# A change to a kernel

A Trainium2 kernel in raw Bass. Each change is traced through the code before it is run; then its result is given, and at the end why.

## The inputs

From the reference program:

~~~python
D_MODEL = 1024
BATCH = 1
SEQ = 1024
DEPTH = 1
N_MEM = 256
D_MIX = D_MODEL
D_RNN = D_MIX // 2
RNN_HEADS = 8
RNN_HEAD_DIM = D_RNN // RNN_HEADS
CONV_WIDTH = 4
LRU_C = 8.0
D_POOL = D_MIX // 4
POOL_WINDOWS = (2, 4, 8, 16)
POOL_GROUPS = len(POOL_WINDOWS)
POOL_GROUP_DIM = D_POOL // POOL_GROUPS
MAX_WINDOW = max(POOL_WINDOWS)
D_XATTN = D_MIX // 4
XATTN_HEADS = 4
XATTN_HEAD_DIM = D_XATTN // XATTN_HEADS
D_IN = 2 * D_RNN + D_POOL + D_XATTN
N_EXPERTS = 32
TOP_K = 4
D_FF = D_MODEL
SWIGLU_ALPHA = 1.702
SWIGLU_LIMIT = 7.0
MOE_BLOCK = 128
RMS_EPS = 1e-6
kernel_name = "hymba_rglru_pool_memxattn_moe"
_drawn_inputs = setup_inputs
def setup_inputs(seed: int = 0) -> dict:
    key = jax.random.key(seed)
    ks = jax.random.split(key, 24)
    f32 = jnp.float32
    L = DEPTH
    def nrm(k, shape, scale):
        return jax.random.normal(k, shape, f32) * scale
    a_c = jax.random.uniform(ks[9], (L, D_RNN), f32, 0.9, 0.999)
    a0 = a_c ** (1.0 / LRU_C)
    lru_lambda = jnp.log(a0) - jnp.log1p(-a0)
    return {
        "x": nrm(ks[0], (BATCH, SEQ, D_MODEL), 1.0),
        "mem": nrm(ks[1], (BATCH, N_MEM, D_MODEL), 1.0),
        "norm_mix_g": 1.0 + nrm(ks[2], (L, D_MODEL), 0.02),
        "w_in": nrm(ks[3], (L, D_MODEL, D_IN), D_MODEL ** -0.5),
        "conv_w": nrm(ks[4], (L, CONV_WIDTH, D_RNN), CONV_WIDTH ** -0.5),
        "conv_b": nrm(ks[5], (L, D_RNN), 0.01),
        "w_rg_a": nrm(ks[6], (L, RNN_HEADS, RNN_HEAD_DIM, RNN_HEAD_DIM), RNN_HEAD_DIM ** -0.5),
        "b_rg_a": nrm(ks[7], (L, D_RNN), 0.01),
        "w_rg_i": nrm(ks[8], (L, RNN_HEADS, RNN_HEAD_DIM, RNN_HEAD_DIM), RNN_HEAD_DIM ** -0.5),
        "b_rg_i": nrm(ks[10], (L, D_RNN), 0.01),
        "lru_lambda": lru_lambda,
        "w_pool": nrm(ks[11], (L, POOL_GROUPS, POOL_GROUP_DIM, POOL_GROUP_DIM), POOL_GROUP_DIM ** -0.5),
        "pool_scale": 1.0 + nrm(ks[12], (L, D_POOL), 0.1),
        "mem_norm_g": 1.0 + nrm(ks[13], (L, D_MODEL), 0.02),
        "w_mem_kv": nrm(ks[14], (L, D_MODEL, 2 * D_XATTN), D_MODEL ** -0.5),
        "w_out": nrm(ks[15], (L, D_MIX, D_MODEL), D_MIX ** -0.5),
        "norm_ffn_g": 1.0 + nrm(ks[16], (L, D_MODEL), 0.02),
        "w_router": nrm(ks[17], (L, D_MODEL, N_EXPERTS), D_MODEL ** -0.5),
        "b_router": nrm(ks[18], (L, N_EXPERTS), 0.01),
        "w_gu": nrm(ks[19], (L, N_EXPERTS, D_MODEL, 2 * D_FF), D_MODEL ** -0.5),
        "b_gu": nrm(ks[20], (L, N_EXPERTS, 2 * D_FF), 0.01),
        "w_down": nrm(ks[21], (L, N_EXPERTS, D_FF, D_MODEL), D_FF ** -0.5),
        "b_down": nrm(ks[22], (L, N_EXPERTS, D_MODEL), 0.01),
        "final_norm_g": 1.0 + nrm(ks[23], (D_MODEL,), 0.02),
    }
def setup_inputs(seed=0):
    import zlib
    import numpy as np
    out = dict(_drawn_inputs(seed))
    spreads = {}
    factors = {'b_rg_a': 52.001,
     'b_rg_i': 31.595,
     'mem_norm_g': 4.605,
     'b_gu': 8.0,
     'b_down': 8.0,
     'final_norm_g': 8.448,
     'b_router': 2.97}
    for name, (base, spread) in spreads.items():
        noise = np.random.default_rng([zlib.crc32(name.encode()), seed]).standard_normal(out[name].shape)
        drawn = base * np.exp(spread * noise) if base else spread * noise
        out[name] = __import__('jax').numpy.asarray(drawn.astype(out[name].dtype))
    for name, factor in factors.items():
        out[name] = (out[name] * factor).astype(out[name].dtype)
    return out
~~~

## The kernel

This version passes the check below. Parts that the changes do not touch are left out, as marked.

~~~python
import concourse.bass as bass
import numpy as np
from concourse import mybir
from contextlib import ExitStack
F32 = mybir.dt.float32
F32R = mybir.dt.float32r
I32 = mybir.dt.int32
U32 = mybir.dt.uint32
ALU = mybir.AluOpType
ACT = mybir.ActivationFunctionType
AX = mybir.AxisListType
P = 128
SEQ, D = 1024, 1024
TT, KT = SEQ // P, D // P
HALF = 512
N_MEM = 256
MT = N_MEM // P
D_RNN, D_POOL, D_XATTN = 512, 256, 256
D_IN = 2 * D_RNN + D_POOL + D_XATTN
RT, PT_ = D_RNN // P, D_POOL // P
CONV = 4
POOL_WINDOWS = (2, 4, 8, 16)
PAD = max(POOL_WINDOWS)
HEADS, HD = 4, 64
E, TOPK = 32, 4
FF = D
EPS = 1e-6
# ... lines 28 to 33 stand in the diff
ROWS = SEQ + DUMP
GU_CH, DN_CH = 4, 2
CH = GU_CH + DN_CH
HALFK = KT // 2
RAW = 4
SPLIT = 6
AHEAD = SPLIT // 2
V_CONVW, V_CONVB, V_BA, V_BI, V_LAM, V_PS, V_GMIX, V_GMEM, V_N = 0, 16, 20, 24, 28, 32, 34, 42, 50
def hold(eng, sem, value, held):
    eng.wait_ge(sem, value)
    eng.sem_inc(held, 1)
def ring_value(item, slots):
    return 16 * (item // slots + 1)
def mixer_phase(nc, dram, scratch, shared):
    ctx = ExitStack()
    with ctx:
        def sb(name, shape, dt=F32):
            return ctx.enter_context(nc.sbuf_tensor(name, shape, dt))
        def sem(name):
            return ctx.enter_context(nc.semaphore(name))
        raw, utab, ps = shared["raw"], shared["utab"], shared["ps"]
        def bank(i, n=1):
            return ps[:, i:i + n, :]
        rows = sb("rows", [P, 3, D])
# ... lines 58 to 71 left out
        h2 = [c_tile(2)[:, 0:D], c_tile(3)]
# ... lines 73 to 111 left out
        ucol = sb("ucol", [P, 12])
# ... lines 113 to 362 left out
        def _(dve):
            steps = [0]
            def link(ins):
                steps[0] += 1
                ins.then_inc(dve_step, 1)
                dve.wait_ge(dve_step, steps[0])
# ... lines 369 to 482 left out
            def o_evac(t):
                dve.wait_ge(o_ready, t + 1)
                V.tensor_copy(mixedT[:, RT + PT_:KT, t * P:(t + 1) * P],
                              bank(2 + t % 2)[:, 0, 0:2 * P].rearrange("p (c t) -> p c t", c=2)).then_inc(o_done, 1)
# ... lines 487 to 491 left out
            def residual(t):
# ... lines 493 to 497 left out
                V.tensor_tensor(x2[t % 2], bank(2 * (t % 2), 2).rearrange("p b n -> p (b n)"), rows[:, item % 3, :],
                                ALU.add).then_inc(x2_done, 1)
            def norm(t):
                i = t % 2
                dve.wait_ge(ss2_done, t + 1)
                V.tensor_scalar(ms2[:, i:i + 1], ss2[:, i:i + 1], 1.0 / D, EPS, ALU.mult, ALU.add).then_inc(ms2_done, 1)
# ... lines 504 to 507 left out
                V.scalar_tensor_tensor(h2[i], x2[i], rs2[:, i:i + 1], g2_row, ALU.mult, ALU.mult).then_inc(h2_done, 1)
            def pick(t):
# ... lines 510 to 517 left out
                V.tensor_reduce(mask[:, :], onehot[:, :, :].rearrange("p j e -> p e j"), AX.X, ALU.add).then_inc(mask_done, 1)
# ... lines 519 to 548 left out
            link(V.tensor_tensor_scan(end, ones[:, 0:E], total, 0.0, ALU.mult, ALU.add))
            expert, b_, row0, two, first_u, left = (ucol[:, i:i + 1] for i in range(6))
            link(V.tensor_scalar(le, end, iota_p[:, 0:1], None, ALU.is_le))
            link(V.tensor_reduce(expert, le, AX.X, ALU.add))
            link(V.tensor_tensor(cnt[:, 4, :], le, total, ALU.mult))
            link(V.tensor_reduce(first_u, cnt[:, 4, :], AX.X, ALU.add))
            link(V.tensor_tensor(b_, iota_p[:, 0:1], first_u, ALU.subtract))
            link(V.tensor_scalar(cnt[:, 5, :], iota_e[:, :], expert, None, ALU.is_equal))
            link(V.tensor_tensor(cnt[:, 6, :], cnt[:, 5, :], rows_of, ALU.mult))
# ... lines 558 to 563 stand in the diff
            link(V.tensor_scalar(ucol[:, 7:8], ucol[:, 7:8], float(UNIT), None, ALU.mult))
            V.tensor_copy(ucol[:, 9:10], end[:, E - 1:E]).then_inc(ucol_done, 1)
            dve.wait_ge(utab_ready, 1)
            link(V.tensor_copy(utab[0:1, :], bank(6)[0:1, 0, :]))
        @block.tensor
        def _(pe):
            T = nc.tensor
            pe.wait_ge(vrows_in, 16 * 8)
            pe.wait_ge(consts, 1)
            T.transpose(bank(0)[:, 0, 0:V_N], vrows[0:V_N, :], ident[0:V_N, 0:V_N]).then_inc(vecT_ready, 1)
            for s in range(NORMED):
# ... lines 575 to 577 left out
                for k in range(KT):
                    last = T.transpose(bank(4 + 2 * (s % 2) + k // 4)[:, 0, (k % 4) * P:(k % 4 + 1) * P],
                                       rows[:, s % 3, k * P:(k + 1) * P], ident[:, :])
                last.then_inc(xT_ready, 1)
            def project(n):
                pe.wait_ge(w_in_in[n % 3], ring_value(n, 3))
                for h in range(2):
# ... lines 585 to 594 left out
                    for k in range(KT):
                        last = T.matmul(bank(2 * (n % 2) + h)[:, 0, :], w_in_sb[:, n % 3, k, :],
                                        xnT[:, k, h * HALF:(h + 1) * HALF], start=(k == 0), stop=(k == KT - 1))
                    last.then_inc(proj_ready, 1)
            def keys_values():
# ... lines 600 to 605 left out
                for m in range(MT):
                    for k in range(KT):
                        last = T.matmul(bank(5)[:, 0, m * D_XATTN:(m + 1) * D_XATTN], memnT[:, k, m * P:(m + 1) * P],
                                        w_kv_sb[:, k, D_XATTN:2 * D_XATTN], start=(k == 0), stop=(k == KT - 1))
                last.then_inc(kv_ready, 1)
            def gates(c):
# ... lines 612 to 617 left out
                for g in range(2):
                    for h in range(2):
                        last = T.matmul(bank(4 + 2 * g + h)[:, 0, :], blockdiag[:, g * RT + c, :],
                                        uc[:, h * HALF:(h + 1) * HALF], start=True, stop=True)
                last.then_inc(gates_ready, 1)
# ... lines 623 to 628 left out
            def pool_map(j):
# ... lines 630 to 632 left out
                for h in range(2):
                    last = T.matmul(bank(4 + 2 * j + h)[:, 0, :], blockdiag[:, 2 * RT + j, :],
                                    m_t[:, h * HALF:(h + 1) * HALF], start=True, stop=True)
                last.then_inc(pool_ready, 1)
# ... lines 637 to 676 left out
            def out_project(t):
# ... lines 678 to 684 left out
                for k in range(KT):
                    for h in range(2):
                        last = T.matmul(bank(2 * (t % 2) + h)[:, 0, :], mixedT[:, k, t * P:(t + 1) * P],
                                        w_out_sb[:, k, h * HALF:(h + 1) * HALF], start=(k == 0), stop=(k == KT - 1))
                last.then_inc(out_ready, 1)
            def route(t):
# ... lines 691 to 695 left out
                for k in range(KT):
                    last = T.transpose(bank(4 + k // 4)[:, 0, (k % 4) * P:(k % 4 + 1) * P],
                                       h2[t % 2][:, k * P:(k + 1) * P], ident[:, :])
                last.then_inc(h2T_ready, 1)
# ... lines 700 to 704 left out
                for k in range(KT):
                    last = T.matmul(bank(6)[:, 0, 0:E], h2T[t % 2][:, k, :], w_r_sb[:, k, :],
                                    start=(k == 0), stop=(k == KT - 1))
                last.then_inc(logits_ready, 1)
            def rank(t):
# ... lines 710 to 714 left out
                T.matmul(bank(7)[:, 0, E:2 * E], ones[:, :], mask[:, :], start=True, stop=True).then_inc(rank_ready, 1)
# ... lines 716 to 724 left out
            for i in range(4):
                last = T.matmul(bank(6)[0:1, 0, i * P:(i + 1) * P], ucol[:, 6 + i:7 + i], ident[:, :], start=True, stop=True)
            last.then_inc(utab_ready, 1)
def load_half(sp, dram, shared, expert, j):
    at = bass.ds(expert, 1) if not isinstance(expert, int) else slice(expert, expert + 1)
    c, h = j // 2, j % 2
    ks = slice(h * HALFK, (h + 1) * HALFK)
    slot, signal = shared["raw"][:, j % RAW, :, :], shared["raw_in"][j % RAW]
    if c < GU_CH:
        w = dram["w_gu"][0, at].rearrange("a (k p) n -> p (a k) n", p=P)
        q = FF // GU_CH
        for g in range(2):
            lo = g * FF + c * q
            sp.dma_start(slot[:, :, g * q:(g + 1) * q], w[:, ks, lo:lo + q]).then_inc(signal, 16)
    else:
        w = dram["w_down"][0, at].rearrange("a (k p) n -> p (a k) n", p=P)
        lo = (c - GU_CH) * HALF
        for g in range(2):
            part = slice(h * HALFK + g * HALFK // 2, h * HALFK + (g + 1) * HALFK // 2)
            sp.dma_start(slot[:, g * HALFK // 2:(g + 1) * HALFK // 2, :], w[:, part, lo:lo + HALF]).then_inc(signal, 16)
def expert_phase(nc, dram, scratch, shared):
    ctx = ExitStack()
    with ctx:
        def sb(name, shape, dt=F32):
            return ctx.enter_context(nc.sbuf_tensor(name, shape, dt))
        def sem(name):
            return ctx.enter_context(nc.semaphore(name))
        raw, utab, ps, raw_in = shared["raw"], shared["utab"], shared["ps"], shared["raw_in"]
# ... lines 753 to 762 stand in the diff
        gu = sb("gu", [P, 2, 2, HALF])
        sg = sb("sg", [P, 2, 2, HALF // 2])
        next_list = sb("next_list", [P, 2, 2], I32)
        this_list = sb("this_list", [P, 2, 2], I32)
        stand_in = sb("stand_in", [1, 2], I32)
        ident = sb("ident2", [P, P])
        hi_done, lo_done, mm_done, acc_free = (sem(n) for n in ("hi_done", "lo_done", "mm_done", "acc_free"))
        gmin_done, sig_done, h_done, pool_step = (sem(n) for n in ("gmin_done", "sig_done2", "h_done", "pool_step2"))
        hT_ready, hT_hi_done, hT_lo_done = (sem(n) for n in ("hT_ready", "hT_hi_done", "hT_lo_done"))
        xT_ready, xT_hi_done, xT_lo_done = (sem(n) for n in ("xT_ready2", "xT_hi_done", "xT_lo_done"))
# ... lines 773 to 783 stand in the diff
            return eng.value_load(utab[0:1, 3 * P:3 * P + 1], min_val=1, max_val=E + TOPK * SEQ // UNIT)
        @block.sync
        def _(sp):
            n = n_units(sp)
            with sp.Fori(0, n) as u:
                expert = unit_value(sp, 0, u, E - 1)
                after = unit_value(sp, 0, u + 1, E - 1)
                for j in range(RAW, RAW + 2 * CH):
# ... lines 792 to 798 left out
        def _(pool):
            G = nc.gpsimd
            n = n_units(pool)
            pool.memset(ident[:, :], 0.0).then_inc(pool_step, 1)
            pool.wait_ge(pool_step, 1)
            pool.affine_select(out=ident[:, :], in_=ident[:, :], compare_op=ALU.not_equal, fill=1.0,
                               base=0, pattern=[[-1, P]], channel_multiplier=1).then_inc(id_done, 1)
            def load_list(dst, row0, signal):
                pool.dma_start(dst[:, :, :], scratch["table"][bass.ds(row0, UNIT), :]
                               .rearrange("(b p) w -> p b w", p=P)).then_inc(signal, 16)
            def gather(two):
# ... lines 810 to 819 stand in the diff
                pool.dma_start(x_rows[0:1, :, :].rearrange("p b n -> p (b n)"), dram["b_gu"][0, bass.ds(expert, 1)])\
                    .then_inc(b_gu_in, 16)
# ... lines 822 to 827 stand in the diff
            first = unit_value(pool, 0, 0, E - 1)
            gate_up_bias(first)
            pool.wait_ge(b_gu_in, 16)
            gate_up_bias_spread()
# ... lines 832 to 845 stand in the diff
                    def swiglu(nb, c=c, par=par):
                        gate, up = gu[:, par, 0:nb, 0:Q], gu[:, par, 0:nb, Q:2 * Q]
                        G.tensor_tensor(gate, gate, sg[:, par, 0:nb, :], ALU.mult).then_inc(pool_step, 1)
                        pool.wait_ge(pool_step, GU_CH * u + c + 2)
                        G.tensor_tensor(up, up, gate, ALU.mult).then_inc(h_done, 1)
                    with pool.If(two > 0):
                        swiglu(2)
                    with pool.Else():
                        swiglu(1)
                    if c == 0:
# ... lines 856 to 859 left out
                        pool.dma_start(y[0:1, 0, :], dram["b_down"][0, bass.ds(expert, 1)]).then_inc(b_dn_in, 16)
                    if c == 1:
                        hold(pool, next_in, 16 * (u + 2), held["pool"])
                        hold(pool, xT_ready, KT // 2 * (u + 1), held["pool"])
                        gather(two_next)
                        hold(pool, b_dn_in, 16 * (u + 1), held["pool"])
                        G.partition_broadcast(b_dn_row[:, :], y[0:1, 0, :]).then_inc(b_dn_done, 1)
                hold(pool, xT_ready, KT // 2 * (u + 2), held["pool"])
                gate_up_bias(expert_next)
# ... lines 869 to 878 stand in the diff
                    out=scratch["acc"], out_offset=bass.IndirectOffsetOnAxis(ap=this_list[:, 0, 0:1], axis=0),
                    in_=y[:, 0, :], in_offset=None, compute_op=ALU.add).then_inc(added, 16)
            hold(pool, added, 32 * n + 32, held["pool"])
            hold(pool, x_in, 32 * (n + 1), held["pool"])
            hold(pool, next_in, 16 * (n + 1), held["pool"])
        @block.scalar
        def _(act):
            n = n_units(act)
            def split_hi(j):
# ... lines 888 to 914 stand in the diff
                        up = gu[:, c % 2, 0:nb, Q:2 * Q]
                        nc.scalar.activation(sg[:, c % 2, 0:nb, :], gu[:, c % 2, 0:nb, 0:Q], ACT.Sigmoid,
                                             scale=SWIGLU_ALPHA).then_inc(sig_done, 1)
                        act.wait_ge(gmin_done, 2 * (GU_CH * u + c) + 2)
                        nc.scalar.activation(up, up, ACT.Copy, bias=1.0).then_inc(sig_done, 1)
                    with act.If(two > 0):
                        for_nb(2)
                    with act.Else():
                        for_nb(1)
# ... lines 924 to 931 stand in the diff
                    with act.Else():
                        for_nb(1)
                def gate_y(c):
                    i = c - GU_CH
                    hold(act, y_biased, DN_CH * u + i + 1, held["act"])
                    cols = slice(i * HALF, (i + 1) * HALF)
                    gates = this_list[:, :, 1].bitcast(F32)
                    hold(act, this_in, 16 * (u + 1), held["act"])
                    with act.If(two > 0):
                        nc.scalar.activation(y[:, 1, cols], y[:, 1, cols], ACT.Copy, scale=gates[:, 1:2])
# ... lines 942 to 1001 stand in the diff
                        if c >= 2:
                            hold(dve, hT_ready, GU_CH * u + c - 1, held["dve"])
                        bias = b_gu_row[:, :, c * Q:(c + 1) * Q]
                        dst = lambda nb: gu[:, c % 2, 0:nb, :]
                    else:
                        if c == GU_CH:
                            hold(dve, b_dn_done, u + 1, held["dve"])
                            hold(dve, added, 32 * u + 32, held["dve"])
# ... lines 1010 to 1058 stand in the diff
            n = n_units(pe)
            def transpose_x(base, two, after_unit, groups=range(KT // 2)):
                for g in groups:
                    if g >= 2 or after_unit:
                        pe.wait_ge(xT_lo_done, base + g - 1)
                    def block_of(b, g=g):
                        for j in range(2):
                            last = T.transpose(ps[:, 6 + g % 2, (2 * j + b) * P:(2 * j + b + 1) * P],
                                               x_rows[:, b, (2 * g + j) * P:(2 * g + j + 1) * P], ident[:, :])
                        return last
                    with pe.If(two > 0):
                        block_of(1)
# ... lines 1071 to 1098 stand in the diff
                    if c >= 2:
                        pe.wait_ge(hT_lo_done, GU_CH * u + c - 1 + 1)
                    else:
                        pe.wait_ge(hT_lo_done, GU_CH * u + 1)
                    def block_of(b):
                        for j in range(2):
                            last = T.transpose(ps[:, 4 + c % 2, (2 * j + b) * P:(2 * j + b + 1) * P],
                                               gu[:, c % 2, b, Q + j * P:Q + (j + 1) * P], ident[:, :])
                        return last
# ... lines 1108 to 1136 stand in the diff
        def sb(name, shape, dt=F32):
            return ctx.enter_context(nc.sbuf_tensor(name, shape, dt))
        def sem(name):
            return ctx.enter_context(nc.semaphore(name))
        acc = sb("acc_sb", [P, TT, D])
        square = sb("square", [P, D])
        gain = sb("gain", [P, D])
        stat = sb("stat", [P, 4, TT])
        acc_in = [sem(f"acc_in{t}") for t in range(TT)]
        gain_in, ssq, msq, root, inv, normed, out_done = (
            sem(n) for n in ("gain_in", "ssq", "msq", "root", "inv", "normed", "out_done"))
        block = ctx.enter_context(nc.Block("final"))
        @block.sync
        def _(sp):
            for t in range(TT):
                sp.dma_start(acc[:, t, :], scratch["acc"][t * P:(t + 1) * P, :]).then_inc(acc_in[t], 16)
            for t in range(TT):
                sp.wait_ge(normed, t + 1)
                sp.dma_start(out[0, t * P:(t + 1) * P, :], acc[:, t, :]).then_inc(out_done, 16)
            sp.wait_ge(out_done, 16 * TT)
        @block.scalar
        def _(act):
            act.dma_start(gain[:, :], dram["final_norm_g"].unsqueeze(0).broadcast_to([P, D])).then_inc(gain_in, 16)
            for t in range(TT):
# ... lines 1161 to 1163 left out
                nc.scalar.activation(square[:, :], acc[:, t, :], ACT.Square, accum_out=stat[:, 0, t:t + 1]).then_inc(ssq, 1)
# ... lines 1165 to 1167 left out
        def _(dve):
            V = nc.vector
            for t in range(TT):
                dve.wait_ge(ssq, t + 1)
                V.tensor_scalar(stat[:, 1, t:t + 1], stat[:, 0, t:t + 1], 1.0 / D, EPS, ALU.mult, ALU.add).then_inc(msq, 1)
# ... lines 1173 to 1179 left out
def hymba_moe_kernel(nc, dram, out):
    scratch = {
        "h2": nc.dram_tensor("h2_rows", (ROWS, D), F32, kind="Internal").ap(),
        "acc": nc.dram_tensor("acc_rows", (ROWS, D), F32, kind="Internal").ap(),
        "table": nc.dram_tensor("token_lists", (E * CAP, 2), I32, kind="Internal").ap(),
    }
    with ExitStack() as ctx:
        shared = {
            "raw": ctx.enter_context(nc.sbuf_tensor("raw_weights", [P, RAW, HALFK, HALF], F32)),
            "utab": ctx.enter_context(nc.sbuf_tensor("unit_table", [1, 4 * P], I32)),
            "ps": ctx.enter_context(nc.psum_tensor("ps", [P, 8, HALF], F32)),
            "raw_in": [ctx.enter_context(nc.semaphore(f"raw_in{i}")) for i in range(RAW)],
# ... lines 1192 to 1213 left out
~~~

## The check

Each version is built for the chip and then run in the instruction-level simulator with its race detector on. The run must end, and the outputs must be finite and agree with the reference within bounds. A version can fail by a data race, a semaphore race, a deadlock, NaN or inf, wrong values, a read of memory that it has not written, or a refusal by the build. The simulator fills memory that was never written with NaN and refuses most reads of bytes that still belong to an earlier tile.

## Change 1, to the kernel above

~~~diff
--- before.py
+++ after.py
@@ -28,6 +28,7 @@
 LRU_C = 8.0
 SWIGLU_ALPHA, SWIGLU_LIMIT = 1.702, 7.0
 UNIT = 256
+TAIL = P // 2
 CAP = SEQ
 UNITS_PER_E = CAP // UNIT
 DUMP = P
@@ -558,6 +559,7 @@
             link(V.tensor_reduce(left, cnt[:, 6, :], AX.X, ALU.add))
             link(V.scalar_tensor_tensor(left, b_, -float(UNIT), left, ALU.mult, ALU.add))
             link(V.tensor_scalar(ucol[:, 8:9], left, float(P), None, ALU.is_gt))
+            link(V.scalar_tensor_tensor(ucol[:, 8:9], left, float(P + TAIL), ucol[:, 8:9], ALU.is_gt, ALU.add))
             link(V.tensor_scalar(ucol[:, 6:7], expert, float(E - 1), None, ALU.min))
             link(V.scalar_tensor_tensor(row0, expert, float(UNITS_PER_E), b_, ALU.mult, ALU.add))
             link(V.tensor_scalar(ucol[:, 7:8], row0, float(E * UNITS_PER_E - 1), None, ALU.min))
@@ -753,10 +755,8 @@
         w_hi = sb("w_hi", [P, SPLIT, HALFK, HALF], F32R)
         w_lo = sb("w_lo", [P, SPLIT, HALFK, HALF], F32R)
         x_rows = sb("x_rows", [P, 2, D])
-        xT_hi = sb("xT_hi", [P, KT, UNIT], F32R)
-        xT_lo = sb("xT_lo", [P, KT, UNIT], F32R)
-        hT_hi = sb("hT_hi", [P, KT, UNIT], F32R)
-        hT_lo = sb("hT_lo", [P, KT, UNIT], F32R)
+        xT = sb("xT", [P, KT, 4 * P], F32R)
+        hT = sb("hT", [P, KT, 4 * P], F32R)
         y = sb("y", [P, 2, D])
         b_gu_row = sb("b_gu_row", [P, 2, FF])
         b_dn_row = sb("b_dn_row", [P, D])
@@ -773,11 +773,16 @@
         y_biased, y_gated = sem("y_biased"), sem("y_gated")
         b_gu_in, b_dn_in, next_in, this_in, x_in, added = (
             sem(n) for n in ("b_gu_in", "b_dn_in", "next_in", "this_in", "x_in", "added"))
-        id_done = sem("id_done")
+        cleared = sem("cleared")
+        id_done, tail_step = sem("id_done"), sem("tail_step")
         b_gu_done, b_dn_done = sem("b_gu_done"), sem("b_dn_done")
         held = {e: sem(f"held_{e}") for e in ("sp", "pool", "act", "dve", "pe")}
         Q = FF // GU_CH
         block = ctx.enter_context(nc.Block("experts"))
+        def rounded(buf, pair, nb):
+            return buf[:, 2 * pair:2 * pair + 2, :].rearrange("p k (b s t) -> p k b s t", b=2, s=2)[:, :, 0:nb, 0, :]
+        def transposed(bank, nb):
+            return ps[:, bank, :].rearrange("p (k b t) -> p k b t", k=2, b=2)[:, :, 0:nb, :]
         def unit_value(eng, row, u, top):
             return eng.value_load(utab[0:1, bass.ds(u + row * P, 1)], min_val=0, max_val=top)
         def n_units(eng):
@@ -810,10 +815,15 @@
                 pool.indirect_dma_start(
                     out=x_rows[:, 0, :], out_offset=None, in_=scratch["h2"],
                     in_offset=bass.IndirectOffsetOnAxis(ap=next_list[:, 0, 0:1], axis=0)).then_inc(x_in, 16)
+                def second(rows):
+                    pool.indirect_dma_start(
+                        out=x_rows[0:rows, 1, :], out_offset=None, in_=scratch["h2"],
+                        in_offset=bass.IndirectOffsetOnAxis(ap=next_list[0:rows, 1, 0:1], axis=0)).then_inc(x_in, 16)
                 with pool.If(two > 0):
-                    pool.indirect_dma_start(
-                        out=x_rows[:, 1, :], out_offset=None, in_=scratch["h2"],
-                        in_offset=bass.IndirectOffsetOnAxis(ap=next_list[:, 1, 0:1], axis=0)).then_inc(x_in, 16)
+                    with pool.If(two > 1):
+                        second(P)
+                    with pool.Else():
+                        second(TAIL)
                 with pool.Else():
                     pool.dma_start(stand_in[:, :], scratch["table"][0:1, :]).then_inc(x_in, 16)
             def gate_up_bias(expert):
@@ -822,6 +832,9 @@
             def gate_up_bias_spread():
                 G.partition_broadcast(b_gu_row[:, :, :].rearrange("p g f -> p (g f)"),
                                       x_rows[0:1, :, :].rearrange("p b n -> p (b n)")).then_inc(b_gu_done, 1)
+            for buf in (x_rows[TAIL:P, 1, :], y[TAIL:P, 1, :], gu[TAIL:P, :, 1, :]):
+                pool.memset(buf, 0.0).then_inc(cleared, 1)
+            pool.wait_ge(cleared, 3)
             for i in range(2):
                 pool.dma_start(stand_in[:, :], scratch["table"][0:1, :]).then_inc(added, 16)
                 pool.wait_ge(added, 16 * (i + 1))
@@ -832,14 +845,14 @@
             pool.wait_ge(b_gu_done, 1)
             load_list(next_list, unit_value(pool, 1, 0, E * CAP - UNIT), next_in)
             pool.wait_ge(next_in, 16)
-            gather(unit_value(pool, 2, 0, 1))
+            gather(unit_value(pool, 2, 0, 2))
             with pool.Fori(0, n) as u:
                 expert = unit_value(pool, 0, u, E - 1)
                 expert_next = unit_value(pool, 0, u + 1, E - 1)
                 row0 = unit_value(pool, 1, u, E * CAP - UNIT)
                 row0_next = unit_value(pool, 1, u + 1, E * CAP - UNIT)
-                two = unit_value(pool, 2, u, 1)
-                two_next = unit_value(pool, 2, u + 1, 1)
+                two = unit_value(pool, 2, u, 2)
+                two_next = unit_value(pool, 2, u + 1, 2)
                 for c in range(GU_CH):
                     par = c % 2
                     hold(pool, sig_done, 2 * (GU_CH * u + c + 1), held["pool"])
@@ -869,10 +882,15 @@
                 hold(pool, b_gu_in, 16 * (u + 2), held["pool"])
                 gate_up_bias_spread()
                 hold(pool, y_gated, DN_CH * (u + 1), held["pool"])
+                def add_second(rows):
+                    pool.indirect_dma_start(
+                        out=scratch["acc"], out_offset=bass.IndirectOffsetOnAxis(ap=this_list[0:rows, 1, 0:1], axis=0),
+                        in_=y[0:rows, 1, :], in_offset=None, compute_op=ALU.add).then_inc(added, 16)
                 with pool.If(two > 0):
-                    pool.indirect_dma_start(
-                        out=scratch["acc"], out_offset=bass.IndirectOffsetOnAxis(ap=this_list[:, 1, 0:1], axis=0),
-                        in_=y[:, 1, :], in_offset=None, compute_op=ALU.add).then_inc(added, 16)
+                    with pool.If(two > 1):
+                        add_second(P)
+                    with pool.Else():
+                        add_second(TAIL)
                 with pool.Else():
                     pool.dma_start(stand_in[:, :], scratch["table"][0:1, :]).then_inc(added, 16)
                 pool.indirect_dma_start(
@@ -888,27 +906,27 @@
                 nc.scalar.activation(w_hi[:, j % SPLIT, :, :], raw[:, j % RAW, :, :], ACT.Copy).then_inc(hi_done, 1)
             def x_hi(nb):
                 def emit(g):
-                    nc.scalar.activation(xT_hi[:, 2 * g:2 * g + 2, 0:nb * P],
-                                         ps[:, 6 + g % 2, :].rearrange("p (k t) -> p k t", k=2)[:, :, 0:nb * P],
+                    nc.scalar.activation(rounded(xT, g, nb),
+                                         transposed(6 + g % 2, nb),
                                          ACT.Copy).then_inc(xT_hi_done, 1)
                 return emit
-            def next_x(base, two):
+            def next_x(base, two, groups):
                 with act.If(two > 0):
-                    for g in range(KT // 2):
+                    for g in groups:
                         act.wait_ge(xT_ready, base + g + 1)
                         x_hi(2)(g)
                 with act.Else():
-                    for g in range(KT // 2):
+                    for g in groups:
                         act.wait_ge(xT_ready, base + g + 1)
                         x_hi(1)(g)
             act.preload_act_table(ACT.Sigmoid)
-            next_x(0, unit_value(act, 2, 0, 1))
+            next_x(0, unit_value(act, 2, 0, 2), range(KT // 2))
             for j in range(SPLIT):
                 act.wait_ge(raw_in[j % RAW], 32 * (j // RAW + 1))
                 split_hi(j)
             with act.Fori(0, n) as u:
-                two = unit_value(act, 2, u, 1)
-                two_next = unit_value(act, 2, u + 1, 1)
+                two = unit_value(act, 2, u, 2)
+                two_next = unit_value(act, 2, u + 1, 2)
                 def sigmoid(c):
                     hold(act, gmin_done, 2 * (GU_CH * u + c) + 1, held["act"])
                     def for_nb(nb):
@@ -924,8 +942,8 @@
                 def h_hi(c):
                     hold(act, hT_ready, GU_CH * u + c + 1, held["act"])
                     for_nb = lambda nb: nc.scalar.activation(
-                        hT_hi[:, 2 * c:2 * c + 2, 0:nb * P],
-                        ps[:, 4 + c % 2, :].rearrange("p (k t) -> p k t", k=2)[:, :, 0:nb * P],
+                        rounded(hT, c, nb),
+                        transposed(4 + c % 2, nb),
                         ACT.Copy).then_inc(hT_hi_done, 1)
                     with act.If(two > 0):
                         for_nb(2)
@@ -942,60 +960,79 @@
                         nc.scalar.activation(y[:, 0, cols], y[:, 0, cols], ACT.Copy, scale=gates[:, 0:1]).then_inc(y_gated, 1)
                     with act.Else():
                         nc.scalar.activation(y[:, 0, cols], y[:, 0, cols], ACT.Copy, scale=gates[:, 0:1]).then_inc(y_gated, 1)
-                def splits(c, hs):
-                    for h in hs:
-                        j = 2 * (c + AHEAD) + h
+                def refill(c, h):
+                    j = 2 * (c + AHEAD) + h
+                    def emit():
+                        act.wait_ge(mm_done, 2 * (CH * u + c) + h + 1)
                         act.wait_ge(raw_in[j % RAW], 32 * 2 * CH // RAW * u + 32 * (j // RAW + 1))
                         split_hi(j)
+                    if j < 2 * CH:
+                        emit()
+                    else:
+                        with act.If(u + 1 < n):
+                            emit()
                 for c in range(CH):
-                    hold(act, mm_done, CH * u + c + 1, held["act"])
-                    if c < AHEAD:
-                        splits(c, (0,))
+                    if c == GU_CH:
+                        h_hi(c - 1)
+                        next_x(KT // 2 * (u + 1), two_next, (0, 1))
+                    if c == CH - 1:
+                        next_x(KT // 2 * (u + 1), two_next, (2, 3))
+                    refill(c, 0)
+                    if c == CH - 1:
+                        gate_y(c - 1)
+                    if 0 < c < GU_CH:
+                        h_hi(c - 1)
+                    if c == GU_CH - 1:
                         sigmoid(c)
-                        if c:
-                            h_hi(c - 1)
-                        splits(c, (1,))
-                    else:
-                        if c < GU_CH:
-                            sigmoid(c)
-                            h_hi(c - 1)
-                        with act.If(u + 1 < n):
-                            splits(c, (0, 1))
-                        if c == GU_CH - 1:
-                            next_x(KT // 2 * (u + 1), two_next)
-                            h_hi(c)
-                        if c >= GU_CH:
-                            gate_y(c)
+                    refill(c, 1)
+                    if c < GU_CH - 1:
+                        sigmoid(c)
+                gate_y(CH - 1)
         @block.vector
         def _(dve):
             V = nc.vector
             n = n_units(dve)
-            dve.sem_inc(acc_free, 1)
+            dve.sem_inc(acc_free, 2)
             dve.sem_inc(hT_lo_done, 1)
             def split_lo(j, before):
                 dve.wait_ge(hi_done, before + j + 1)
                 V.tensor_tensor(w_lo[:, j % SPLIT, :, :], raw[:, j % RAW, :, :], w_hi[:, j % SPLIT, :, :].bitcast(F32),
                                 ALU.subtract).then_inc(lo_done, 1)
-            def next_x(base, two):
-                def emit(g, nb):
-                    dve.wait_ge(xT_hi_done, base + g + 1)
-                    V.tensor_tensor(xT_lo[:, 2 * g:2 * g + 2, 0:nb * P],
-                                    ps[:, 6 + g % 2, :].rearrange("p (k t) -> p k t", k=2)[:, :, 0:nb * P],
-                                    xT_hi[:, 2 * g:2 * g + 2, 0:nb * P].bitcast(F32), ALU.subtract).then_inc(xT_lo_done, 1)
+            def remainders(buf, pair, bank, two, signal, wait):
+                def sub(rows, b0, nb, at):
+                    cols = buf[:, 2 * pair:2 * pair + 2, :]
+                    hi = cols.rearrange("p k (b s t) -> p k b s t", b=2, s=2)[:, :, b0:b0 + nb, 0, 0:rows]
+                    out = cols[:, :, at:at + rows].unsqueeze(2) if nb == 1 else \
+                        cols.rearrange("p k (b s t) -> p k b s t", b=2, s=2)[:, :, :, 1, :]
+                    return V.tensor_tensor(out, transposed(bank, 2)[:, :, b0:b0 + nb, 0:rows], hi.bitcast(F32), ALU.subtract)
+                wait()
+                if two == 2:
+                    sub(P, 0, 2, P).then_inc(signal, 1)
+                else:
+                    if two == 1:
+                        sub(TAIL, 1, 1, 2 * P + TAIL)
+                    sub(P, 0, 1, P).then_inc(signal, 1)
+            def per_blocks(two, emit):
                 with dve.If(two > 0):
-                    for g in range(KT // 2):
-                        emit(g, 2)
+                    with dve.If(two > 1):
+                        emit(2)
+                    with dve.Else():
+                        emit(1)
                 with dve.Else():
-                    for g in range(KT // 2):
-                        emit(g, 1)
-            next_x(0, unit_value(dve, 2, 0, 1))
+                    emit(0)
+            def next_x(base, two, groups):
+                def emit(case):
+                    for g in groups:
+                        remainders(xT, g, 6 + g % 2, case, xT_lo_done, lambda g=g: dve.wait_ge(xT_hi_done, base + g + 1))
+                per_blocks(two, emit)
+            next_x(0, unit_value(dve, 2, 0, 2), range(KT // 2))
             for j in range(SPLIT):
                 split_lo(j, 0)
             with dve.Fori(0, n) as u:
-                two = unit_value(dve, 2, u, 1)
-                two_next = unit_value(dve, 2, u + 1, 1)
+                two = unit_value(dve, 2, u, 2)
+                two_next = unit_value(dve, 2, u + 1, 2)
                 def evacuate(c):
-                    hold(dve, mm_done, CH * u + c + 1, held["dve"])
+                    hold(dve, mm_done, 2 * (CH * u + c) + 2, held["dve"])
                     if c < GU_CH:
                         if c == 0:
                             hold(dve, b_gu_done, u + 1, held["dve"])
@@ -1010,49 +1047,57 @@
                         i = c - GU_CH
                         bias = b_dn_row[:, i * HALF:(i + 1) * HALF].rearrange("p (g q) -> p g q", g=2)
                         dst = lambda nb: y[:, 0:nb, i * HALF:(i + 1) * HALF]
-                    def emit(nb):
-                        ins = V.tensor_tensor(dst(nb).rearrange("p b (g q) -> p b g q", g=2),
-                                              ps[:, 2 * (c % 2):2 * (c % 2) + nb, :].rearrange("p b (g q) -> p b g q", g=2),
-                                              bias.unsqueeze(1).broadcast_to([P, nb, 2, HALF // 2]), ALU.add)
-                        ins.then_inc(acc_free, 1)
+                    def biased(out, acc, bias, nb):
+                        return V.tensor_tensor(out.rearrange("p b (g q) -> p b g q", g=2),
+                                               acc.rearrange("p b (g q) -> p b g q", g=2),
+                                               bias.unsqueeze(1).broadcast_to([bias.shape[0], nb, 2, HALF // 2]), ALU.add)
+                    acc = ps[:, 2 * (c % 2):2 * (c % 2) + 2, :]
+                    def clip(nb):
+                        gate, up = gu[:, c % 2, 0:nb, 0:Q], gu[:, c % 2, 0:nb, Q:2 * Q]
+                        V.tensor_scalar(gate, gate, SWIGLU_LIMIT, None, ALU.min).then_inc(gmin_done, 1)
+                        V.tensor_scalar(up, up, -SWIGLU_LIMIT, SWIGLU_LIMIT, ALU.max, ALU.min).then_inc(gmin_done, 1)
+                    def finish(nb):
                         if c >= GU_CH:
                             V.engine_nop().then_inc(y_biased, 1)
                         if c < GU_CH:
-                            gate, up = gu[:, c % 2, 0:nb, 0:Q], gu[:, c % 2, 0:nb, Q:2 * Q]
-                            dve.wait_ge(acc_free, CH * u + c + 2)
-                            V.tensor_scalar(gate, gate, SWIGLU_LIMIT, None, ALU.min).then_inc(gmin_done, 1)
-                            V.tensor_scalar(up, up, -SWIGLU_LIMIT, SWIGLU_LIMIT, ALU.max, ALU.min).then_inc(gmin_done, 1)
+                            dve.wait_ge(acc_free, CH * u + c + 3)
+                            clip(nb)
                     with dve.If(two > 0):
-                        emit(2)
+                        with dve.If(two > 1):
+                            biased(dst(2), acc, bias, 2).then_inc(acc_free, 1)
+                            dve.sem_inc(tail_step, 1)
+                        with dve.Else():
+                            tail = dst(2)[0:TAIL, 1:2, :]
+                            biased(tail, acc[TAIL:P, 1:2, :], bias[TAIL:P], 1).then_inc(tail_step, 1)
+                            biased(dst(1), acc[:, 0:1, :], bias, 1)
+                            dve.wait_ge(tail_step, CH * u + c + 1)
+                            V.tensor_tensor(tail, acc[0:TAIL, 1:2, :], tail, ALU.add).then_inc(acc_free, 1)
+                        finish(2)
                     with dve.Else():
-                        emit(1)
+                        biased(dst(1), acc[:, 0:1, :], bias, 1).then_inc(acc_free, 1)
+                        dve.sem_inc(tail_step, 1)
+                        finish(1)
                 def h_lo(c):
                     hold(dve, hT_hi_done, GU_CH * u + c + 1, held["dve"])
-                    for_nb = lambda nb: V.tensor_tensor(
-                        hT_lo[:, 2 * c:2 * c + 2, 0:nb * P],
-                        ps[:, 4 + c % 2, :].rearrange("p (k t) -> p k t", k=2)[:, :, 0:nb * P],
-                        hT_hi[:, 2 * c:2 * c + 2, 0:nb * P].bitcast(F32), ALU.subtract).then_inc(hT_lo_done, 1)
-                    with dve.If(two > 0):
-                        for_nb(2)
-                    with dve.Else():
-                        for_nb(1)
-                for c in range(CH):
-                    j = 2 * (c + AHEAD)
-                    evacuate(c)
-                    if c < AHEAD:
+                    per_blocks(two, lambda case: remainders(hT, c, 4 + c % 2, case, hT_lo_done, lambda: None))
+                def refill(c, h):
+                    j = 2 * (c + AHEAD) + h
+                    if j < 2 * CH:
                         split_lo(j, 2 * CH * u)
-                        if c:
-                            h_lo(c - 1)
-                        split_lo(j + 1, 2 * CH * u)
                     else:
-                        if c < GU_CH:
-                            h_lo(c - 1)
                         with dve.If(u + 1 < n):
                             split_lo(j, 2 * CH * u)
-                            split_lo(j + 1, 2 * CH * u)
-                        if c == GU_CH - 1:
-                            next_x(KT // 2 * (u + 1), two_next)
-                            h_lo(c)
+                for c in range(CH):
+                    if c == GU_CH:
+                        h_lo(c - 1)
+                        next_x(KT // 2 * (u + 1), two_next, (0, 1))
+                    if c == CH - 1:
+                        next_x(KT // 2 * (u + 1), two_next, (2, 3))
+                    refill(c, 0)
+                    evacuate(c)
+                    if 0 < c < GU_CH:
+                        h_lo(c - 1)
+                    refill(c, 1)
         @block.tensor
         def _(pe):
             T = nc.tensor
@@ -1071,28 +1116,35 @@
                     block_of(0).then_inc(xT_ready, 1)
             pe.wait_ge(id_done, 1)
             pe.wait_ge(x_in, 32)
-            transpose_x(0, unit_value(pe, 2, 0, 1), False)
+            transpose_x(0, unit_value(pe, 2, 0, 2), False)
             with pe.Fori(0, n) as u:
-                two = unit_value(pe, 2, u, 1)
-                two_next = unit_value(pe, 2, u + 1, 1)
-                def three_pass(c, b, k, first, last_k):
-                    hi, lo = (xT_hi, xT_lo) if c < GU_CH else (hT_hi, hT_lo)
-                    rows_b = slice(b * P, (b + 1) * P)
+                two = unit_value(pe, 2, u, 2)
+                two_next = unit_value(pe, 2, u + 1, 2)
+                def part(c, b, ks):
+                    xs = xT if c < GU_CH else hT
                     out = ps[:, 2 * (c % 2) + b, :]
-                    T.matmul(out, hi[:, k, rows_b], w_hi[:, (2 * c + k // HALFK) % SPLIT, k % HALFK, :], start=first, stop=False)
-                    T.matmul(out, hi[:, k, rows_b], w_lo[:, (2 * c + k // HALFK) % SPLIT, k % HALFK, :], start=False, stop=False)
-                    return T.matmul(out, lo[:, k, rows_b], w_hi[:, (2 * c + k // HALFK) % SPLIT, k % HALFK, :], start=False, stop=last_k)
-                def part(c, b, ks):
                     for k in ks:
-                        last = three_pass(c, b, k, k == 0, k == KT - 1)
+                        slot, kk = (2 * c + k // HALFK) % SPLIT, k % HALFK
+                        hi, lo = (xs[:, k, (2 * b + i) * P:(2 * b + i + 1) * P] for i in range(2))
+                        T.matmul(out, hi, w_hi[:, slot, kk, :], start=k == 0, stop=False)
+                        T.matmul(out, hi, w_lo[:, slot, kk, :], start=False, stop=False)
+                        last = T.matmul(out, lo, w_hi[:, slot, kk, :], start=False, stop=k == KT - 1)
                     return last
-                def chunk(c, ks, base_lo):
-                    for h in range(2):
-                        half = [k for k in ks if k // HALFK == h]
-                        if half:
-                            pe.wait_ge(lo_done, base_lo + 2 * c + h + 1)
+                def tail_part(c, ks):
+                    xs = xT if c < GU_CH else hT
+                    out = ps[:, 2 * (c % 2) + 1, :]
+                    for k in ks:
+                        slot, kk = (2 * c + k // HALFK) % SPLIT, k % HALFK
+                        both = xs[:, k, 2 * P:2 * P + 2 * TAIL]
+                        T.matmul(out, both, w_hi[:, slot, kk, :], start=k == 0, stop=False)
+                        T.matmul(out, both, w_lo[:, slot, kk, :], start=False, stop=k == KT - 1)
+                def steps(c, ks):
+                    pe.wait_ge(lo_done, 2 * CH * u + 2 * c + ks[0] // HALFK + 1)
                     with pe.If(two > 0):
-                        part(c, 1, ks)
+                        with pe.If(two > 1):
+                            part(c, 1, ks)
+                        with pe.Else():
+                            tail_part(c, ks)
                     return part(c, 0, ks)
                 def transpose_h(c):
                     hold(pe, h_done, GU_CH * u + c + 1, held["pe"])
@@ -1108,29 +1160,28 @@
                     with pe.If(two > 0):
                         block_of(1)
                     block_of(0).then_inc(hT_ready, 1)
-                base_lo = 2 * CH * u
+                first_half, second_half = range(HALFK), range(HALFK, KT)
                 pe.wait_ge(xT_lo_done, KT // 2 * (u + 1))
                 for c in range(GU_CH):
-                    if c < 2:
-                        pe.wait_ge(acc_free, CH * u + 1)
-                    else:
-                        pe.wait_ge(acc_free, CH * u + c - 1 + 1)
-                    chunk(c, range(KT), base_lo).then_inc(mm_done, 1)
+                    pe.wait_ge(acc_free, CH * u + c - 1 + 2)
+                    steps(c, first_half).then_inc(mm_done, 1)
+                    steps(c, second_half).then_inc(mm_done, 1)
                     if c:
                         transpose_h(c - 1)
-                pe.wait_ge(acc_free, CH * u + GU_CH - 1 + 1)
+                pe.wait_ge(acc_free, CH * u + GU_CH - 1 + 2)
                 pe.wait_ge(hT_lo_done, GU_CH * u + 2 + 1)
-                chunk(GU_CH, range(3), base_lo)
+                steps(GU_CH, first_half).then_inc(mm_done, 1)
+                pe.wait_ge(hT_lo_done, GU_CH * u + 3 + 1)
+                steps(GU_CH, range(HALFK, KT - 2))
+                transpose_h(GU_CH - 1)
                 pe.wait_ge(x_in, 32 * (u + 2))
                 transpose_x(KT // 2 * (u + 1), two_next, True, (0, 1))
-                pe.wait_ge(hT_lo_done, GU_CH * u + 3 + 1)
-                chunk(GU_CH, range(3, KT - 2), base_lo)
+                pe.wait_ge(hT_lo_done, GU_CH * (u + 1) + 1)
+                steps(GU_CH, range(KT - 2, KT)).then_inc(mm_done, 1)
+                pe.wait_ge(acc_free, CH * u + CH - 2 + 2)
+                steps(CH - 1, first_half).then_inc(mm_done, 1)
                 transpose_x(KT // 2 * (u + 1), two_next, True, (2, 3))
-                transpose_h(GU_CH - 1)
-                pe.wait_ge(hT_lo_done, GU_CH * (u + 1) + 1)
-                chunk(GU_CH, range(KT - 2, KT), base_lo).then_inc(mm_done, 1)
-                pe.wait_ge(acc_free, CH * u + GU_CH + 1)
-                chunk(GU_CH + 1, range(KT), base_lo).then_inc(mm_done, 1)
+                steps(CH - 1, second_half).then_inc(mm_done, 1)
 def final_phase(nc, dram, scratch, out):
     ctx = ExitStack()
     with ctx:
~~~

### Trace

1. Hunks in order.
- `TAIL` = 64.
- Mixer: `ucol[:, 8:9]` becomes 0, 1 or 2.
- `xT`, `hT` [P, 8, 512] replace the four hi/lo buffers at equal bytes.
- New semaphores `cleared`, `tail_step`; views `rounded`, `transposed`.
- Pool: 64-row gather and scatter-add; three memsets of partitions 64..127; `two` bound 2.
- ACT: new views; `refill` waits on `mm_done`, now counted twice per chunk; loop reordered.
- DVE: `acc_free` seed 2; `remainders`; tail branch in `evacuate`; loop reordered.
- PE: `part`, `tail_part`, `steps`; order of the last two chunks.

2. `two`. `(left > 192) + (left > 128)` gives 0 up to 128 rows, 1 for 129..192, 2 above. With 4096 assignments over 32 experts the mean is 128 rows, so case 1 runs often.

3. Layout. Per k, the columns of `xT` are hi0 0:128, lo0 128:256, hi1 256:384, lo1 384:512. In case 1 ACT writes both hi blocks whole. `sub(TAIL, 1, 1, 320)` reads 256:320 and writes 320:384 after `wait()` on the hi copy. `both` = 256:384 is then [hi | lo] of 64 tokens. PSUM partitions 0..63 get hi·(w_hi+w_lo), 64..127 get lo·(w_hi+w_lo), and their sum is the full product. The first `sub` has no increment; the second, later on the FIFO DVE queue, carries `signal`. Do the transposes read unwritten rows? `x_rows`, `gu` and `y` partitions 64..127 of block 1 are zeroed, and `pool.wait_ge(cleared, 3)` precedes every later Pool signal. PE starts on `x_in`; DVE's first write to `gu` waits on `b_gu_done`.

4. Tail evacuation operands. `biased(tail, acc[TAIL:P, 1:2, :], bias[TAIL:P], 1)` has one PSUM input and one SBUF input, both from partition 64, with the output at partition 0; start 64 is a quadrant boundary. The final add has one PSUM input and `tail`, both from partition 0. The bias is broadcast to all partitions and added once. `tail_step` rises once per chunk in every branch, so `CH*u + c + 1` is this chunk's increment, which orders the read of `tail`.

5. `acc_free`. After evacuate(c) the value is 6u+c+3, matching the wait before `clip`. PE chunk c waits 6u+c+1, which is evacuate(c−2), the previous reader of the same bank pair. At u=0, c=0 and 1 need 1 and 2, met by the seed. c=4 waits 6u+5 (evacuate 2), c=5 waits 6u+6 (evacuate 3). The earlier code waited `CH*u+1` with seed 1 at c=0, which was evacuate(5) of the previous unit; the new wait covers only evacuate(4), sufficient for banks 0 and 1.

6. Weight slots. refill(c,h) writes slot (2c+h+6)%6, the slot of half 2c+h, after `mm_done` ≥ 12u+2c+h+1, the last matmul on that half. For c=4 the increments follow k 0..3 and k 6..7; matmuls complete in program order (the Trainium skill, PSUM). DVE's `w_lo` write follows through `hi_done` ≥ 12u+j+1. PE's `lo_done` wait 12u+2c+h+1 counts halves globally: 6 from the prologue, 12 per unit.

7. Deadlock? c=0..3: ACT runs refill(c,0), h_hi(c−1), refill(c,1), sigmoid(c). PE transpose_h(c−1) follows chunk c and needs `h_done` from swiglu(c−1), which needs sigmoid(c−1), at the end of ACT's iteration c−1. But h_hi(c−1) sits in iteration c, behind refill(c,0), and needs PE's transpose_h(c−1), which needs chunk c's second half: half 2c+1, split three chunks earlier. No cycle. At c=3, h_hi(2) waits for transpose_h(2), then sigmoid(3) follows evacuate(3). PE then runs steps(4, first half) and waits `hT_lo_done` ≥ 4u+4, h_lo(2), which comes directly after evacuate(3) on DVE. Halves 8 and 9 are refilled at c=1. transpose_h(3) needs swiglu(3). ACT at c=4 runs h_hi(3), next_x (0,1), in PE's order. `transpose_x` g=0 waits `xT_lo_done` ≥ base−1, already reached. PE's wait 4u+5 is h_lo(3), first in DVE's c=4. g=2 waits base+1, from DVE's next_x (0,1). Pool's final hold on `xT_ready` is met once groups 2 and 3 are transposed. All waits can be met.

8. Is k=3 of `hT` ready in steps(4, first half)? The wait `hT_lo_done` ≥ 4u+3 with seed 1 means h_lo(0) and h_lo(1), pairs 0 and 1, k 0..3. Covered.

9. Overwriting `xT` for the next unit. ACT's x_hi follows `xT_ready`, from transposes issued after all gate/up matmuls on PE. The next unit starts on `xT_lo_done` ≥ 4(u+1). `hT` pair 0 of unit u+1 is written after transpose_h(0), which follows chunk 5 of unit u on PE.

10. PSUM banks 4 and 5, 6 and 7: ACT copy, then DVE through the hi-done waits, then PE through the lo-done waits. Chunk c uses banks 2(c%2), within 0..3. No two engines meet.

11. `y`, `gu`, `sg`. evacuate(4) holds on `added` ≥ 32u+32. gate_y(4) moved to c=5, still behind `y_biased`, which rides on `V.engine_nop()`. In case 1 it follows the final add; an ENGINE_NOP reaches the engine (the Trainium skill, VectorE: DVE Perf Modes). gate_y scales block 1 on all 128 partitions: rows 64..127 hold zero or older finite data, times gates from list entries beyond the count, and are not scattered. Who fills those entries is in left-out lines. In `gu`, rows 64..127 go through clip, sigmoid and swiglu from zero or stale values; clip bounds them, and their transposed columns 320:384 are replaced by lo. evacuate(c≥2) holds on `hT_ready` for c−2. For c=0 and 1 of the next unit, `mm_done` follows transpose_h(2) and (3) in PE order.

12. `b_gu_row` rewrite. `gate_up_bias_spread` follows `xT_ready` ≥ 4(u+2); g=2 needed DVE's next_x (0,1), after evacuate(3). The bias DMA writes partition 0 of `x_rows` after those transposes. The gather at c=1 holds on `xT_ready` ≥ 4(u+1), but the spread reads `x_rows[0:1]`; it is ordered through `b_gu_done`, evacuate(0), `sig_done`.

13. Unsignalled neighbours. `biased(dst(1), ...)` in case 1 has no increment; it writes block 0, and the following add on the same queue carries `acc_free`, which `clip` waits for. ACT's x_hi of group 2 and the h_hi writes touch distinct bytes. The two scatter-adds target distinct tokens or dump rows, as listed in `this_list`.

14. Weighing. No count disagrees, no cycle appears, and the tail arithmetic is exact. The riskiest new access is the tail write to partitions 0..63 from inputs at 64, read back by the add; `dve.wait_ge(tail_step, CH * u + c + 1)` closes it. Residual risks are a builder objection to the partition shift or 4-D views, or `tail_step` being raised by both sequencer and engine increments. The forecast is a pass.

Verdict before the run: it passes the check (chance of passing: 66 in 100).

### Result

The version failed with a data race.

~~~text
RaceCondition: Serialization hazard (Pool instruction with Q7 core 4 writing SBUF partitions 64-79 then Pool instruction with Q7 core 0 writing SBUF partitions 64-79): the earlier instruction is Pool instruction #75 and engine Pool is only synchronized with Pool instructions through #74 when the current instruction issues; two Q7 cores both reading, or both writing, the same 16 SBUF partitions at the same time can corrupt data and hang the Pool engine (seen on trn2 hardware). Make the Pool engine wait for the earlier instruction's completion before it issues the current one.
Earlier instruction:
I-2578 :  PL TensorScalarAffineSelect out=[dt.float32@ident2_set:[[128, 128], [1, 128]]] in=[R[Pool_val_1065353216_2579], dt.float32@ident2_set:[[128, 128], [1, 128]]] base=0 pattern=[[-1, 128]] channel_multiplier=1 compare_op=AluOpType.not_equal fill_value=nan  update:S[id_done]++1
Current instruction:
I-2581 :  PL Memset out=[dt.float32@x_rows_set+132096:[[2048, 64], [1, 1024]]] mode=Const constant=0  update:S[cleared]++1
~~~

## Trying a fix

The message pairs Pool #75, the affine_select on all of ident2, with I-2581, the first new memset, on x_rows. Offset 132096 is 64*2048 + 1024: partition 64, block 1. Cores count from an operand's start partition, so partitions 64-79 belong to core 4 in the select and core 0 in the memset. The select raises id_done, but Pool's last wait, pool_step at 1, covers only the ident memset, #74. The change's loop over x_rows[TAIL:P], y[TAIL:P] and gu[TAIL:P] set this off. Pool must see id_done at 1 before the first of these memsets. All three start at partition 64 and so share one core mapping; the existing cleared wait separates them from later Pool work. Waiting beside the loop leaves the zeroing intact and covers all three.

~~~diff
--- before.py
+++ after.py
@@ -833,4 +833,5 @@
                 G.partition_broadcast(b_gu_row[:, :, :].rearrange("p g f -> p (g f)"),
                                       x_rows[0:1, :, :].rearrange("p b n -> p (b n)")).then_inc(b_gu_done, 1)
+            pool.wait_ge(id_done, 1)
             for buf in (x_rows[TAIL:P, 1, :], y[TAIL:P, 1, :], gu[TAIL:P, :, 1, :]):
                 pool.memset(buf, 0.0).then_inc(cleared, 1)
~~~

The select has already been issued when Pool waits on its own completion, so id_done reaches 1 and no cycle arises. PE's wait for the same count is unaffected. Later Pool operands starting at partition 0 stand behind cleared at 3. The remaining risk is a fault hidden until now in the reordered loop, the nested branches or the tail arithmetic; the recounted waits agree, so a pass is likelier. Chance of passing: 77 in 100.

The patched version passed the check.

The run confirms that one wait on `id_done` removes the reported hazard, and the check reports no second fault; the patched version was not run on a chip. It cures the fault by real completion order and adds no wait among the three memsets. It gives up only the overlap of the select with them. The whole change stays, and no other printed place shows the same slip.

## Why change 1 failed

The deciding rule comes from the message: two Q7 cores must not both read, or both write, the same 16 partitions at once. It goes by partitions, so separate tensors give no protection. The Trainium skill, GPSIMD Engine Reference, adds that consecutive Pool instructions are no barrier between cores. In the earlier kernel DMAs followed the select, and no printed Pool instruction started at partition 64.

The trace in hindsight. Step 3 looked only downstream of the memsets: "`pool.wait_ge(cleared, 3)` precedes every later Pool signal". It never asked what precedes them on the Pool queue. Step 13, "Unsignalled neighbours", covered DVE, ACT and the scatter-adds and skipped the three new Pool instructions.

The unchecked assumption was that Pool instructions on different tensors need no order. In the printed lines of the failing version only PE waits for `id_done`. They also show `pool.wait_ge(pool_step, 1)` between the two Pool instructions on `ident`, a sign that Pool order is not free.

Corrections: step 11 says "clip bounds them", but the gate is capped only from above, by `ALU.min`. Step 7 gives one order for c=0..3 on ACT, but at c=3 the code runs `sigmoid(c)` before `refill(c, 1)`; the conclusion of no cycle does not change. Step 9 gives `xT_lo_done` ≥ 4(u+1) for the next unit, but that is the wait at the start of unit u; unit u+1 starts on 4(u+2). The counts in steps 5, 6 and 8 hold on recount. Step 14 ranked the DVE tail write as the riskiest access; the patched version keeps it unchanged and passes.

To carry over. When a change adds a Pool compute instruction, compare its operands with those of every earlier Pool compute instruction that may still be running. Where two reads, or two writes, share partitions but start at different ones, check that Pool waits for the earlier instruction's completion before it issues the new one, even if the tensors differ.
